# A change to a kernel

A Trainium2 kernel in raw Bass. Each change is traced through the code before it is run; then its result is given, and at the end why.

## The inputs

From the reference program:

~~~python
D_MODEL = 1024
BATCH = 1
SEQ = 256
DEPTH = 2
HEAD_DIM = 64
N_HEADS_A = 4
N_HEADS_B = 4
N_HEADS_C = 4
N_HEADS_D = 4
N_KV_D = 2
DIFF_DIM = HEAD_DIM // 2
IDX_HEADS = 8
IDX_DIM = 64
TOPK_MAX = 256
WINDOW = 128
BLOCK = 128
D_FF = 4 * D_MODEL
D_PLE = 256
ROPE_THETA = 10000.0
EPS = 1e-6
NEG_INF = -1e30
MIX_WIDTH = (N_HEADS_A + N_HEADS_B + N_HEADS_C + N_HEADS_D) * HEAD_DIM
SPLIT_WIDTHS = (
    N_HEADS_A * HEAD_DIM, N_HEADS_A * HEAD_DIM, N_HEADS_A * HEAD_DIM,
    IDX_HEADS * IDX_DIM, IDX_DIM, IDX_HEADS,
    N_HEADS_B * HEAD_DIM, N_HEADS_B * HEAD_DIM, N_HEADS_B * HEAD_DIM,
    N_HEADS_B,
    N_HEADS_C * HEAD_DIM, N_HEADS_C * HEAD_DIM, N_HEADS_C * HEAD_DIM,
    N_HEADS_D * HEAD_DIM, N_KV_D * HEAD_DIM, N_KV_D * HEAD_DIM,
)
D_IN = sum(SPLIT_WIDTHS)
ATTN_GROUPS = ((128, 1), (512, 4), (2048, 16))
N_GROUPS = len(ATTN_GROUPS)
HEADS_PER_GROUP = 6
N_ATTN_HEADS = N_GROUPS * HEADS_PER_GROUP
ATTN_WIDTH = N_ATTN_HEADS * HEAD_DIM
def setup_inputs(seed=0):
    out = dict(first_inputs(seed))
    for name, value in second_inputs(seed + 1).items():
        if name != "x":
            out[name + "_2"] = value
    return out
def setup_inputs(seed=0):
    import zlib
    import numpy as np
    out = dict(_drawn_inputs(seed))
    spreads = {}
    factors = {'lambda_q2': 5.467,
     'diff_subln': 2.851,
     'norm_pre_mlp': 2.765,
     'norm_post_mlp': 2.983,
     'rel_bias_2': 8.0,
     'b_in_2': 8.0,
     'sinks': 4.735}
    for name, (base, spread) in spreads.items():
        noise = np.random.default_rng([zlib.crc32(name.encode()), seed]).standard_normal(out[name].shape)
        drawn = base * np.exp(spread * noise) if base else spread * noise
        out[name] = __import__('jax').numpy.asarray(drawn.astype(out[name].dtype))
    for name, factor in factors.items():
        out[name] = (out[name] * factor).astype(out[name].dtype)
    return out
~~~

## The kernel

This version passes the check below. Parts that the changes do not touch are left out, as marked.

~~~python
import math
from contextlib import ExitStack
import numpy as np
import concourse.bass as bass
from concourse import mybir
F32 = mybir.dt.float32
F32R = mybir.dt.float32r
BF16 = mybir.dt.bfloat16
I32 = mybir.dt.int32
ALU = mybir.AluOpType
ACT = mybir.ActivationFunctionType
AX = mybir.AxisListType
# ... lines 13 to 52 left out
U_OUT, U_MLP, U_PLE0, U_DN7, U_PLE1, UNITS1 = 14, 18, 48, 49, 51, 56
# ... lines 54 to 117 left out
def program(nc, a, out):
    bias_rows = nc.dram_tensor("bias_rows", (18, P, 512), F32, kind="Internal").ap()
    with ExitStack() as ctx:
# ... lines 121 to 285 left out
        def _(sp):
# ... lines 287 to 305 left out
            with sp.Fori(0, DEPTH) as L:
# ... lines 307 to 338 left out
                unit(0, L, U_PLE1, rows(a["w_ple_proj"], L, 0, 2, COLS, COLS), 2, COLS, U_PLE1 % RAW)
                for n in range(4):
                    u = U_PLE1 + 1 + n
# ... lines 342 to 418 left out
        def size(blk, c):
            if blk == 0:
                return UK * LAST1 if c in (12, 13) else 2 * COLS if c in (U_PLE0, U_PLE1) else UNIT
# ... lines 422 to 425 left out
            small_unit = c >= UNITS2 - 2 or (c >= V_FFN + 4 and c % RAW < 2)
            return 2 * COLS if small_unit else UNIT
        def logit_set(q, x):
            m = JOBS2[q][1]
            n = (m + 1) * P
            g = G[:, 2 * x:2 * x + 2, :].rearrange("p b s -> p (b s)")
            return g[:, 0:3 * n].rearrange("p (g s) -> p g s", g=3)
        def heads_out(q):
            return T[:, (T2_JOB + job_end(JOBS2, q)) % 2, 0:P]
        def logit(q, u):
            return G[:, 2 * (q % 2) + u % 2, u // 2 * S:(u // 2 + 1) * S]
        def rope(eng, engine, scratch, col, heads, d, tab):
            h = d // 2
            x = Z[:, :, col:col + heads * d].rearrange("p m (h d) -> p m h d", d=d)
            u = scratch[:, 0:TILES * heads * d].rearrange("p (m h d) -> p m h d", m=TILES, d=d)
            sin = lambda a_, b_: sind[:, :, tab + a_:tab + b_].unsqueeze(2).to_broadcast([P, TILES, heads, b_ - a_])
            cos = cosd[:, :, tab:tab + d].unsqueeze(2).to_broadcast([P, TILES, heads, d])
            engine.tensor_tensor(u[:, :, :, 0:h], x[:, :, :, h:d], sin(0, h), ALU.mult)
            engine.tensor_tensor(u[:, :, :, h:d], x[:, :, :, 0:h], sin(h, d), ALU.mult)
            eng.drain()
            engine.tensor_tensor(x, x, cos, ALU.mult)
            eng.drain()
            return engine.tensor_tensor(x, x, u, ALU.add)
        def pair(n):
            return A[:, :, :] if n == 2 else G[:, 2 * n:2 * n + 2, :]
        @block.tensor
        def _(pe):
            def unit(blk, L, i, c, hx, lx, k0, kb, cols, dst, first, last):
                hi = whi[:, c % PARTS, 0:kb * cols].rearrange("p (k n) -> p k n", n=cols)
                lo = wlo[:, c % PARTS, 0:kb * cols].rearrange("p (k n) -> p k n", n=cols)
                pe.wait_ge(s_hi.sem, s_hi.at(blk, L, 4 * i + c + 1))
                for k in range(kb):
                    for m in range(TILES):
                        rows = slice(m * P, (m + 1) * P)
                        nc.tensor.matmul(dst(m), hx[:, k0 + k, rows], hi[:, k, :], start=first and k == 0, stop=False)
                        nc.tensor.matmul(dst(m), lx[:, k0 + k, rows], hi[:, k, :], start=False, stop=False)
                pe.wait_ge(s_lo.sem, s_lo.at(blk, L, 4 * i + c + 1))
                for k in range(kb):
                    for m in range(TILES):
                        mm = nc.tensor.matmul(dst(m), hx[:, k0 + k, m * P:(m + 1) * P], lo[:, k, :],
                                              start=False, stop=last and k == kb - 1)
                mm.then_inc(s_used.sem, 1)
            def half_unit(blk, L, m, c, hx, lx, k0, kb, dst, first, last):
                hi = whi[:, c % PARTS, 0:kb * COLS].rearrange("p (k n) -> p k n", n=COLS)
                lo = wlo[:, c % PARTS, 0:kb * COLS].rearrange("p (k n) -> p k n", n=COLS)
                rows = slice(m * P, (m + 1) * P)
                pe.wait_ge(s_hi.sem, s_hi.at(blk, L, c + 1))
                for k in range(kb):
                    nc.tensor.matmul(dst(m), hx[:, k0 + k, rows], hi[:, k, :], start=first and k == 0, stop=False)
                    nc.tensor.matmul(dst(m), lx[:, k0 + k, rows], hi[:, k, :], start=False, stop=False)
                pe.wait_ge(s_lo.sem, s_lo.at(blk, L, c + 1))
                for k in range(kb):
                    mm = nc.tensor.matmul(dst(m), hx[:, k0 + k, rows], lo[:, k, :], start=False,
                                          stop=last and k == kb - 1)
                if m == 1:
                    mm.then_inc(s_used.sem, 1)
                return mm
            def last_columns(blk, L, c, hx, lx, k0, kb, banks, first=False):
                for m in range(TILES):
                    for n in range(2):
                        mm = half_unit(blk, L, m, c + n, hx, lx, k0, kb, bank_pair(banks[n]), first, True)
                    if m == 0:
                        mm.then_inc(s_half.sem, 1)
            def bank_pair(n, cols=COLS):
                return lambda m: pair(n)[:, m, 0:cols]
            def chunk(blk, L, i, c, group, cols=COLS, hx=XH, lx=XL):
                for k in range(2):
                    unit(blk, L, i, c + k, hx, lx, UK * k, UK, cols, bank_pair(group, cols), k == 0, k == 1)
            def transposes(blk, L, i, t, blocks):
                pe.wait_ge(s_tfree.sem, s_tfree.at(blk, L, 2 * i + t - 1))
                for n, src in enumerate(blocks):
                    tr = nc.tensor.transpose(T[:, t % 2, n * P:(n + 1) * P], src, ident[:])
                tr.then_inc(s_t.sem, 1)
            def both(src, blocks):
                return [src[:, m, b * P:(b + 1) * P] for b in blocks for m in range(TILES)]
            def row_turn(blk, L, t, m):
                for b in range(2):
                    transposes(blk, L, 0, t + 2 * m + b, [X[:, m, (UK * b + k) * P:(UK * b + k + 1) * P] for k in range(UK)])
            def first_chunk(blk, L, c, t, xh, x, group=0):
                pe.wait_ge(s_xh.sem, s_xh.at(blk, L, xh))
# ... lines 506 to 512 stand in the diff
                        half_unit(blk, L, m, c + k, XH, XL, UK * k, UK, bank_pair(group), k == 0, k == 1)
            def second_chunk(blk, L, c, between, group=0):
                unit(blk, L, 0, c, XH, XL, 0, UK, COLS, bank_pair(group), True, False)
                between()
                unit(blk, L, 0, c + 1, XH, XL, UK, UK, COLS, bank_pair(group), False, True)
            def turn(blk, L, i, t, src, nblocks, per=2):
                for b in range(0, nblocks, per):
                    transposes(blk, L, i, t + b // per, both(src, range(b, min(b + per, nblocks))))
            def job_outputs(blk, L, q, jobs, t0):
                kind, m, x = jobs[q]
                pe.wait_ge(s_tfree.sem, s_tfree.at(blk, L, t0 + job_end(jobs, q)))
                if jobs is JOBS1 and q == 0:
                    pe.wait_ge(s_evac.sem, s_evac.at(0, L, CH1))
                pe.wait_ge(s_o.sem, s_o.at(blk, L, q - 1))
                if kind == "E":
                    for h in range(2):
                        for g in range(3):
                            for kt in range(m + 1):
                                mm = nc.tensor.matmul(heads_out(q)[:, h * HD:(h + 1) * HD],
                                                      PT2[m][:, h, kt, g * P:(g + 1) * P],
                                                      ZV[:, kt, (g * HG + 2 * x + h) * HD:][:, 0:HD],
                                                      start=g == 0 and kt == 0, stop=g == 2 and kt == m)
                    mm.then_inc(s_pv.sem, 1)
                    return
                for u in range(4):
                    for kt in range(m + 1):
                        col = {"A": A_V + u * HD, "B": B_V + u * HD, "D": D_V + u // 2 * HD,
                               "C": C_V + (2 * (u // 2) + x) * HD}[kind]
                        mm = nc.tensor.matmul(A[:, q % 2, u * HD:(u + 1) * HD], PT[:, q % 2, kt, u * P:(u + 1) * P],
                                              Z[:, kt, col:col + HD], start=kt == 0, stop=kt == m)
                mm.then_inc(s_pv.sem, 1)
            def job_turn(blk, L, q, jobs, t0, probs):
                kind, m, _ = jobs[q]
                pe.wait_ge(s_exp.sem, s_exp.at(blk, L, q + 1))
                for kt in range(m + 1):
                    t = t0 + job_banks(jobs, q) + kt
                    transposes(blk, L, 0, t, [probs[:, q % 2, u, kt * P:(kt + 1) * P] for u in range(4)])
            def pair_turn(L, q, kt):
                m = JOBS2[q][1]
                pe.wait_ge(s_exp.sem, s_exp.at(1, L, q + 1))
                pe.wait_ge(s_o.sem, s_o.at(1, L, q))
                for h in range(2):
                    t = T2_JOB + job_banks(JOBS2, q) + 2 * kt + h
                    transposes(1, L, 0, t, [PR2[m][:, h, g, kt * P:(kt + 1) * P] for g in range(3)])
            pe.wait_ge(s_bconst, 48)
            nc.tensor.matmul(T[0:18, 0, :], arena[0:32, 256:274], arena[0:32, 512:1024], start=True, stop=True).then_inc(s_bmm, 1)
            pe.sem_inc(s_used.sem, s_used.credit)
            pe.wait_ge(s_xin, 64)
            pe.wait_ge(s_bvec, 1)
            def logits1(L, q):
                kind, m, x = JOBS1[q]
                n = (m + 1) * P
                rows = slice(m * P, (m + 1) * P)
                if kind == "A":
                    pe.wait_ge(s_am.sem, s_am.at(0, L, m + 1))
                if kind in "CD":
                    q0 = Q_TURN_C if kind == "C" else Q_TURN_D
                    pe.wait_ge(s_tfree.sem, s_tfree.at(0, L, T_JOB + job_banks(JOBS1, q0)))
                if kind == "B":
                    pe.wait_ge(s_const3, 48)
                    pe.wait_ge(s_lf.sem, s_lf.at(0, L, 3))
                pe.wait_ge(s_exp.sem, s_exp.at(0, L, q - 1))
                for u in range(4):
                    if kind == "C":
                        qb, kb = 13 + u // 2, 15 + u // 2
                        part = slice(32 * (2 * x + u % 2), 32 * (2 * x + u % 2) + 32)
                    else:
                        qb, kb = {"A": (5 + u // 2, 7 + u // 2), "B": (9 + u // 2, 11 + u // 2),
                                  "D": (17 + u // 2, 19 + u // 2)}[kind]
                        part = slice(HD * (u % 2), HD * (u % 2) + HD)
                    nc.tensor.matmul(logit(q, u)[:, 0:n], QT[part, qb, rows], QT[part, kb, 0:n], start=u < 2, stop=False,
                                     skip_group_check=True)
                def onto(u, lo_, hi_, lhsT, rhs, last):
                    return nc.tensor.matmul(logit(q, u)[:, lo_:hi_], lhsT, rhs, start=False, stop=last and u >= 2,
                                            skip_group_check=True)
                for u in range(4):
                    if kind == "A":
                        mm = onto(u, 0, n, identb[:], amask[:, m, 0:n], True)
                        continue
                    if kind == "B":
# ... lines 593 to 621 left out
            with pe.Fori(0, DEPTH) as L:
# ... lines 623 to 711 left out
                unit(0, L, 0, U_PLE1, YH, YL, 0, 2, COLS, bank_pair(0), True, True)
                pe.wait_ge(s_sq.sem, s_sq.at(0, L, 7))
                pe.wait_ge(s_ng.sem, s_ng.at(0, L, 7))
                first_chunk(0, L, U_PLE1 + 1, T_PX, 2, 2, 1)
                pe.wait_ge(s_pp.sem, s_pp.at(0, L, 2))
                for m in range(TILES):
                    for k in range(2):
                        mm = half_unit(0, L, m, U_PLE1 + 3 + k, XH, XL, UK * k, UK, bank_pair(0), k == 0, k == 1)
# ... lines 720 to 835 left out
        def _(act):
# ... lines 837 to 922 left out
            with act.Fori(0, DEPTH) as L:
# ... lines 924 to 1032 left out
                hi(0, L, 0, U_PLE1)
# ... lines 1034 to 1036 left out
                hi(0, L, 0, U_PLE1 + 1)
                row_hi(0, L, T_PX, 0)
                root(0, L, 7, 4, 1, 1)
                act.wait_ge(s_used.sem, s_used.at(0, L, U_PLE1 + 1))
                act_(PP[:, :, COLS:DM], pair(0), ACT.Copy).then_inc(s_pp.sem, 1)
                hi(0, L, 0, U_PLE1 + 2)
                row_hi(0, L, T_PX, 1)
                his(0, L, 0, U_PLE1 + 3, U_PLE1 + 4)
                for n in range(2):
                    act.wait_ge(s_sgf.sem, s_sgf.at(0, L, n))
                    for m in range(TILES):
                        if n == 1 and m == 0:
                            act.wait_ge(s_half.sem, s_half.at(0, L, 3))
                        else:
                            act.wait_ge(s_used.sem, s_used.at(0, L, U_PLE1 + 3 + 2 * n))
# ... lines 1052 to 1202 left out
        def _(dve):
            tt, ts, stt = nc.vector.tensor_tensor, nc.vector.tensor_scalar, nc.vector.scalar_tensor_tensor
            def lo(blk, L, i, c):
                n, slot = size(blk, c), c % RAW
                dve.wait_ge(s_hi.sem, s_hi.at(blk, L, 4 * i + c + 1))
                tt(wlo[:, c % PARTS, 0:n], raw[:, slot, 0:n], whi[:, c % PARTS, 0:n].bitcast(F32),
                   ALU.subtract).then_inc(s_lo.sem, 1)
            def los(blk, L, i, *cs):
                for c in cs:
                    lo(blk, L, i, c)
# ... lines 1213 to 1365 left out
            with dve.Fori(0, DEPTH) as L:
                row_lo(0, L, 0, 0, prec[:, 0])
                los(0, L, 0, 0, 1)
# ... lines 1369 to 1372 left out
                los(0, L, 0, *range(2, 8))
# ... lines 1374 to 1382 left out
                los(0, L, 0, 8, 9, 10)
# ... lines 1384 to 1439 left out
                        lo(0, L, 0, 13)
                    elif q == 3:
                        dve.wait_ge(s_evac.sem, s_evac.at(0, L, CH1))
                        rope(dve, nc.vector, RT, D_Q, 4, HD, 0).then_inc(s_rope.sem, 1)
                    if q in (0, 1, 4, 5):
                        pick(1, TOPK // 4)
                    if q == 5:
                        mask(1)
                    elif q in (6, 7):
                        lo(0, L, 0, 8 + q)
                run_jobs(0, L, JOBS1, T_JOB, PT, beside)
                turn_lo(0, L, 0, T_MIX, UK, XH, XL)
                dve.drain()
                tt(CS, CO, CO, ALU.mult)
                dve.drain()
                nc.vector.tensor_reduce(stat[:, 0, 1, :], CS.rearrange("p m h d -> p (m h) d"), AX.X, ALU.add)
                dve.drain()
                mean(1, 8, HD).then_inc(s_ms.sem, 1)
                invert(0, L, 2, 1, 8)
                dve.drain()
                co = CO.rearrange("p m h d -> p (m h) d")
                tt(co, co, stat[:, 2, 1, :].unsqueeze(2).to_broadcast([P, 8, HD]), ALU.mult)
                dve.drain()
                c0 = MIX0 + MIXCOL["C"]
                for m in range(TILES):
                    ins = tt(Z[:, m, c0:c0 + 256].rearrange("p (h d) -> p h d", d=HD), CO[:, m],
                             cur[:, 16:80].unsqueeze(1).to_broadcast([P, 4, HD]), ALU.mult)
                ins.then_inc(s_mix.sem, 1)
                lo(0, L, 0, U_OUT + 2)
                turn_lo(0, L, 0, T_MIX + 2, UK, XH[:, UK:KB], XL[:, UK:KB])
                lo(0, L, 0, U_OUT + 3)
                dve.wait_ge(s_gain.sem, s_gain.at(0, L, 2))
                times_gain(L, 2, 0, 0, 0, 1)
                times_gain(L, 2, 0, 0, 1, 0)
                row_mean(2, 0)
                invert(0, L, 3, 2, 1, 0)
                add_normed(2, 0)
                lo(0, L, 0, U_MLP)
                times_gain(L, 2, 0, 1, 0, 1)
                times_gain(L, 2, 0, 1, 1, 0)
                row_mean(2, 1)
                row_lo(0, L, T_N2, 0, prec[:, 1])
                invert(0, L, 4, 2, 1, 1)
                add_normed(2, 1)
                lo(0, L, 0, U_MLP + 1)
                row_lo(0, L, T_N2, 1, prec[:, 1])
                dve.wait_ge(s_ss.sem, s_ss.at(0, L, 2))
                mean(3, 2, DM).then_inc(s_ms.sem, 1)
                invert(0, L, 5, 3, 2).then_inc(s_rs.sem, 1)
                dve.drain()
                def inner(i, j, bank=0):
                    dve.wait_ge(s_act.sem, s_act.at(0, L, i + j + 1))
                    for m in range(TILES):
                        ins = stt(out=H[:, m, :], in0=pair(bank)[:, m, :], scalar=stat[:, 2, 3, m:m + 1], in1=H[:, m, :],
                                  op0=ALU.mult, op1=ALU.mult)
                    ins.then_inc(s_h.sem, 1)
                lo(0, L, 0, U_MLP + 2)
                inner(0, 0, 2)
                turn_lo(0, L, 0, T_P, 2, YH, YL, per=1)
                lo(0, L, 0, U_MLP + 3)
                turn_lo(0, L, 0, T_MLP, UK, MH, ML)
                with dve.Fori(0, 6) as i:
                    los(0, L, i, U_MLP + 4, U_MLP + 5)
                    inner(i, 1)
                    los(0, L, i, U_MLP + 6, U_MLP + 7)
                    turn_lo(0, L, i, T_MLP + 2, UK, MH, ML)
                los(0, L, 0, U_MLP + 28, U_MLP + 29)
                inner(0, 7)
                lo(0, L, 0, U_PLE0)
                turn_lo(0, L, 0, T_MLP + 14, UK, MH, ML)
                los(0, L, 0, U_DN7, U_DN7 + 1)
                times_gain(L, 4, 1, 0, 0, 1)
                times_gain(L, 4, 1, 0, 1, 2)
                row_mean(4, 0)
                invert(0, L, 6, 4, 1, 0)
                add_normed(4, 0)
                lo(0, L, 0, U_PLE1)
                times_gain(L, 4, 1, 1, 0, 1)
                times_gain(L, 4, 1, 1, 1, 2)
                row_mean(4, 1)
# ... lines 1520 to 1528 stand in the diff
                    ins = tt(TMP[:, m], SG[:, m], PP[:, m, cols], ALU.mult)
                    if m == 1:
                        ins.then_inc(s_sgf.sem, 1)
                    dve.drain()
                    return tt(X[:, m, cols], X[:, m, cols], TMP[:, m], ALU.add)
                gated_add(0, 0)
                gated_add(0, 1)
                gated_add(1, 0).then_inc(s_xh.sem, 1)
                gated_add(1, 1).then_inc(s_x.sem, 1)
            with dve.Fori(0, DEPTH) as L:
                row_lo(1, L, 0, 0)
                los(1, L, 0, 0, 1)
                row_lo(1, L, 0, 1)
                def project(i, c, dst, cols=COLS):
                    dve.wait_ge(s_used.sem, s_used.at(1, L, 4 * i + 2 * c + 2))
                    dve.wait_ge(s_bin[c % 2].sem, s_bin[c % 2].at(1, L, i + c // 2 + 1))
                    bank = 2 if SEG1 <= c < SEG1 + ATT_UNITS // 2 else c % 2
                    tt(dst, pair(bank)[:, :, 0:cols], BIN[:, c % 2, 0:cols].unsqueeze(1).to_broadcast([P, TILES, cols]),
                       ALU.add).then_inc(s_evac.sem, 1)
                with dve.Fori(0, 2) as i:
                    for c in range(2):
                        los(1, L, i, 2 * c + 2, 2 * c + 3)
                        project(i, c, ZQK[:, :, bass.ds(i * 1024 + c * COLS, COLS)])
                los(1, L, 0, 10, 11)
                dve.wait_ge(s_used.sem, s_used.at(1, L, 10))
                dve.wait_ge(s_bin[0].sem, s_bin[0].at(1, L, 3))
                half = BIN[:, 0, :].unsqueeze(1).to_broadcast([P, TILES, COLS])
                tt(ZQK[:, :, 2048:2304], pair(0)[:, :, 0:256], half[:, :, 0:256], ALU.add)
                tt(ZV[:, :, 0:256], pair(0)[:, :, 256:512], half[:, :, 256:512], ALU.add).then_inc(s_evac.sem, 1)
                lo(1, L, 0, 12)
                project(0, 5, ZV[:, :, 256:768])
                lo(1, L, 0, 13)
                project(0, 6, ZV[:, :, 768:1152], LAST2)
                def rotate(i, c):
                    x = QK[:, :, bass.ds(i * 1024 + c * COLS, COLS)].rearrange("p m (h e d) -> p m h e d", e=2, d=P)
                    x1, x2 = x[:, :, :, 0], x[:, :, :, 1]
                    cos, sin = (rot[:, n].unsqueeze(2).to_broadcast([P, TILES, 2, P]) for n in range(2))
                    u = RTR[:]
                    tt(u[:, 0], x2, sin, ALU.mult)
                    tt(u[:, 1], x1, sin, ALU.mult)
                    dve.drain()
                    tt(x1, x1, cos, ALU.mult)
                    tt(x2, x2, cos, ALU.mult)
                    dve.drain()
                    tt(x1, x1, u[:, 0], ALU.subtract)
                    ins = tt(x2, x2, u[:, 1], ALU.add)
                    return ins
                los(1, L, 0, V_RET, V_RET + 1)
                dve.wait_ge(s_dec, 16)
                for q in range(len(JOBS2) + 2):
                    c = q // 2
                    if q >= 2:
                        pair_outputs(L, q - 2)
                    if q % 2:
                        project(0, SEG1 + c, QK[:, :, c * COLS:(c + 1) * COLS])
                    if q < len(JOBS2):
                        pair_prep(L, q)
                    lo(1, L, 0, V_RET + 2 + q)
                    if q % 2:
                        dve.drain()
                        rotate(0, c).then_inc(s_rot.sem, 1)
                lo(1, L, 0, V_RET + 10)
                turn_lo(1, L, 0, T2_YA, 3, MH, ML, per=1)
                def decayed(h):
                    dve.wait_ge(s_sc.sem, s_sc.at(1, L, h + 1))
                    tt(SCT[:, h, 0:S], A[:, h % 2, 0:S], decay[:, h].rearrange("p a b -> p (a b)"), ALU.mult)
                    tt(SCT[:, h, S:S + P], A[:, h % 2, S:S + P], decay[:, h, 0], ALU.mult).then_inc(s_sd2.sem, 1)
                for c in range(11, 15):
                    if c > 11:
                        los(1, L, 0, 2 * c + 2, 2 * c + 3)
                    project(0, c, VR[:, :, (c - 11) * COLS:(c - 10) * COLS])
                    if c == 11:
                        lo(1, L, 0, V_RET + 11)
                    if c in (12, 13):
                        decayed(2 * (c - 12))
                        decayed(2 * (c - 12) + 1)
                def normalise(h):
                    dve.wait_ge(s_ro.sem, s_ro.at(1, L, h + 1))
                    for m in range(TILES):
                        nc.vector.bn_stats(bns[:, 2 * (h % 2) + m, :], A[:, m, :])
# ... lines 1609 to 1648 left out
                for n in range(2):
                    los(1, L, 0, *(range(V_RP + 2, V_RP + 6) if n == 0 else [V_OUT]))
# ... lines 1651 to 1655 left out
                    if n == 0:
                        los(1, L, 0, V_RP + 6, V_RP + 7)
# ... lines 1658 to 1707 left out
                with dve.Fori(0, FJ - 2) as i:
                    los(1, L, i, V_FFN + 4, V_FFN + 5)
                    inner2(i, 1)
                    los(1, L, i, V_FFN + 6, V_FFN + 7)
                    turn_lo(1, L, i, T2_FFN + 2, 2, MH, ML, per=1)
                e = 4 * (FJ - 2)
                los(1, L, 0, V_FFN + 4 + e, V_FFN + 5 + e)
                inner2(0, FJ - 1)
                los(1, L, 0, V_FFN + 6 + e, V_FFN + 7 + e)
# ... lines 1717 to 1739 left out
~~~

## The check

Each version is built for the chip and then run in the instruction-level simulator with its race detector on. The run must end, and the outputs must be finite and agree with the reference within bounds. A version can fail by a data race, a semaphore race, a deadlock, NaN or inf, wrong values, a read of memory that it has not written, or a refusal by the build. The simulator fills memory that was never written with NaN and refuses most reads of bytes that still belong to an earlier tile. The race detector takes semaphore waits and drains, with what follows from them, as order. Queue order serves between TensorE's matmuls and transposes, except in the row-tile case below; on another engine it does not order a compute instruction's write after an earlier compute instruction's read, whatever the distance. It also counts as data races, when nothing orders them, two engines on one PSUM bank and 32-partition quadrant, reads included; two matmuls from different row tiles of one tiling mode into one bank and quadrant; and two Pool instructions in which different Q7 cores both read or both write the same 16 partitions, the cores being counted from each operand's start partition. A wait on an engine's compute instruction covers its earlier compute instructions. Most reads of SBUF or PSUM bytes last written under another tensor's name are refused, padding included.

## Change 1, to the kernel above

~~~diff
--- before.py
+++ after.py
@@ -506,7 +506,7 @@
                 row_turn(blk, L, t, 0)
                 for m in range(TILES):
                     for k in range(2):
-                        if (m, k) == (0, 1):
+                        if (m, k) == (1, 0):
                             pe.wait_ge(s_x.sem, s_x.at(blk, L, x))
                             row_turn(blk, L, t, 1)
                         pe.wait_ge(s_tfree.sem, s_tfree.at(blk, L, t + 2 * m + k + 1))
@@ -1520,9 +1520,9 @@
                 row_lo(0, L, T_PX, 0)
                 invert(0, L, 7, 4, 1, 1)
                 add_normed(4, 1)
-                lo(0, L, 0, U_PLE1 + 1)
+                los(0, L, 0, U_PLE1 + 1, U_PLE1 + 2)
                 row_lo(0, L, T_PX, 1)
-                los(0, L, 0, U_PLE1 + 2, U_PLE1 + 3, U_PLE1 + 4)
+                los(0, L, 0, U_PLE1 + 3, U_PLE1 + 4)
                 def gated_add(n, m):
                     cols = slice(n * COLS, (n + 1) * COLS)
                     dve.wait_ge(s_sg.sem, s_sg.at(0, L, 2 * n + m + 1))
~~~

### Trace

1. Hunk 1 (`first_chunk`, PE): the wait on `s_x` and `row_turn(blk, L, t, 1)` move from before half unit (0,1) to before half unit (1,0). This touches the T banks, XH/XL, `s_x`, `s_tfree`, `s_hi`, `s_lo`, and the order of writes to `pair(group)`. Hunk 2 (DVE, T_PX turn): `lo` of U_PLE1+2 (53) moves from after `row_lo(0, L, T_PX, 1)` to before it. This touches raw, wlo, `s_lo`.

2. PE order by hand, T_PX call, c = 52. Before: transposes t, t+1; half (0,0); `s_x`; transposes t+2, t+3; (0,1); (1,0); (1,1). After: t, t+1; (0,0); (0,1); `s_x`; t+2, t+3; (1,0); (1,1). Half (0,1) waits for `s_tfree` t+2, `s_hi` 54 and `s_lo` 54 in unit numbering (c+1 with c = 53). The new dependency is that the row-1 transposes come after `lo` of unit 53.

3. Does a cycle arise at T_PX? The DVE now runs `add_normed(4, 1)`, `los(0, L, 0, U_PLE1 + 1, U_PLE1 + 2)`, then `row_lo(0, L, T_PX, 1)`. Thus `lo` 53 does not sit behind a row-1 turn. With the old DVE order it would have; hunk 2 closes that half.

4. `lo` 53 needs `s_hi` for 53. ACT runs `hi(0, L, 0, U_PLE1 + 1)`, `row_hi(0, L, T_PX, 0)`, `root`, the PP copy, `hi(0, L, 0, U_PLE1 + 2)`, then `row_hi(0, L, T_PX, 1)`. So `hi` 53 precedes the row-1 turn. The PP copy waits for `s_used` at U_PLE1+1, which comes from `unit(0, L, 0, U_PLE1, ...)`, issued before `first_chunk`. `root` 7 feeds from `row_mean(4, 1)`, which precedes `row_lo` 0 on DVE. No edge returns to row 1.

5. Could the raw load or weight slot of unit 53 wait for something after row 1? PARTS and RAW are not printed. In the passing order `hi` 53 already stood ahead of `row_hi` 1 on ACT, and PE increments `s_used` for unit 52 only at m == 1, which needs row 1. A slot needing unit 52 would already have hung, so `hi` 53 has no such dependency. `lo` 53 itself waits for `s_hi` alone, and `s_lo` still rises in unit order 52, 53, 54, 55.

6. T slots: transpose t+2 waits for `s_tfree` t+1 and t+3 for t+2, by `s_tfree.at(blk, L, 2 * i + t - 1)`. Half units (0,0) and (0,1) wait for the same two values, supplied by the row-0 turn. The later (1,0) and (1,1) wait for t+3 and t+4, after both transposes. Every count is reachable.

7. PSUM: does (0,1) now overwrite something that row 1 still needs, without `s_x`? `bank_pair(1)` with m = 0 is `G[:, 2]`, while `times_gain(L, 4, 1, 1, 0, 1)` is the row-1 call; the printed arguments suggest it reads m = 1, `G[:, 3]`, though its body is left out. In any event (0,0) already started a group in the m = 0 bank ahead of `s_x`, so (0,1) adds no bank. `G[:, 3]` is first written at (1,0), after the moved wait.

8. XH/XL: (0,1) reads rows 0 to 127 of blocks UK onward, covered by `s_tfree` t+2. Concurrent row-1 writes go to columns 128 to 255. The accumulation keeps k = 0 with start, then k = 1; transposes between go to T, another tensor.

9. The hunk also alters other `first_chunk` calls. For T_N2 the DVE order is `lo` U_MLP, `row_lo` 0, `lo` U_MLP+1, `row_lo` 1. For block 1 start it is `row_lo` 0, `los(1, L, 0, 0, 1)`, `row_lo` 1. For block 0 start `los(0, L, 0, 0, 1)` follows row 0, with the next lines left out. In the first two, both low parts precede row 1 on DVE, as the new PE order demands. The matching ACT orders and any call later in block 1 are left out; a `row_hi` 1 placed ahead of the second `hi` there would hang, and no printed line shows one.

10. Moved `lo` 53 and its neighbour `lo` 52 use different wlo slots, since PARTS of 1 would have hung or raced already by step 5. `row_lo` 1 touches XL rather than wlo. Nothing was removed with a wait.

11. No fault follows from the printed lines. The riskiest new dependency is PE half (0,1) waiting for the low part of unit 53 before the row-1 turn; `los(0, L, 0, U_PLE1 + 1, U_PLE1 + 2)` with `hi(0, L, 0, U_PLE1 + 2)` ahead of `row_hi(0, L, T_PX, 1)` closes it. The forecast is a pass, with a hang at an unprinted ACT order as the remaining risk.

Verdict before the run: it passes the check (chance of passing: 80 in 100).

### Result

The version passed the check. It also gave the right result on a Trainium2 chip.

## Why change 1 passed

A near version deadlocked:

~~~text
DeadlockException: Deadlock detected!
simulate(): machine quiescent with 17 timeline(s) still parked — deadlock:
  Core 0: DVE waits for ACT, ACT waits for PE, PE waits for DVE.
  The program has branches, so an instruction said to be still to come may never run.
  Core 0: DVE is stuck at I-7760 (TensorTensor, kernel.py:1233): s_thi (Sem110) is 32 and must be >= 33. ACT I-5375 (Activation, kernel.py:838) adds 1 on each pass of its loop, and ACT is stuck in that loop at I-5926; 52 more instructions would add to it.
  Core 0: 
~~~

From that version to this one:

~~~diff
--- before.py
+++ after.py
@@ -1521,7 +1521,7 @@
                 invert(0, L, 7, 4, 1, 1)
                 add_normed(4, 1)
-                lo(0, L, 0, U_PLE1 + 1)
+                los(0, L, 0, U_PLE1 + 1, U_PLE1 + 2)
                 row_lo(0, L, T_PX, 1)
-                los(0, L, 0, U_PLE1 + 2, U_PLE1 + 3, U_PLE1 + 4)
+                los(0, L, 0, U_PLE1 + 3, U_PLE1 + 4)
                 def gated_add(n, m):
                     cols = slice(n * COLS, (n + 1) * COLS)
~~~

The change could most easily break at the second half unit of row 0 in the T_PX turn. With `if (m, k) == (1, 0):` the PE issues half unit (0,1), unit U_PLE1+2, before the row-1 transposes. `half_unit` waits there on `s_lo` for that unit.

`los(0, L, 0, U_PLE1 + 1, U_PLE1 + 2)` keeps it right: the DVE makes that low part before `row_lo(0, L, T_PX, 1)`. The DVE's `lo` needs `s_hi`, and ACT issues `hi(0, L, 0, U_PLE1 + 2)` before `row_hi(0, L, T_PX, 1)`.

The near version has the same PE order but leaves `lo` of U_PLE1+2 after `row_lo` 1. Then the DVE waits in `row_lo` 1 for ACT's row-1 high part, ACT waits for PE's row-1 transposes, and PE waits in (0,1) for the DVE's `s_lo`. The message states that ring, and its DVE wait is on `s_thi`, 32 against 33. Likely that is the wait in `row_lo`, whose body is left out; the message's PE entry is cut off. The two versions differ only in where this `lo` stands.

The deciding rule comes from the code and the message: each queue stops at an unmet wait, so the increment that PE needs must not stand behind a DVE wait that needs PE's later work.

The trace in hindsight. The forecast was right. Steps 2 to 4 decided it: half unit (0,1) now needs the low part of U_PLE1+2 before the row-1 transposes, and both that `lo` and its `hi` stand ahead of the row-1 turn. Step 3 also foretold the near version's ring.

In step 2 the number 54 is the argument `c + 1` that `half_unit` passes to `s_hi.at` and `s_lo.at` with c = 53, U_PLE1 being 51, so it holds. 

Steps 7 and 9 rested on left-out lines: the body of `times_gain`, the other ACT orders and the later calls in block 1. Step 5 inferred slot freedom from the earlier order without `PARTS` and `RAW`. The result settles the doubt about a hang in the unprinted orders.

To carry over. When a PE matmul is moved ahead of a turn, check that the DVE and ACT instructions which feed its waits also stand ahead of their own waits on that turn, at each call of the shared helper.
